# A change to a kernel

A Trainium2 kernel in Tile for eight cores. Each change is traced through the code before it is run; then its result is given, and at the end why.

## The inputs

From the reference program:

~~~python
D_MODEL = 1024
BATCH = 1
SEQ = 1024
DEPTH = 1
PLE_DIM = 256
MIX_WIDTH = D_MODEL
POOL_WIDTH = MIX_WIDTH // 2
POOL_WINDOWS = (2, 4, 8, 16)
N_POOL_GROUPS = len(POOL_WINDOWS)
POOL_GROUP = POOL_WIDTH // N_POOL_GROUPS
HEAD_DIM = 64
ATTN_WIDTH = MIX_WIDTH - POOL_WIDTH
N_Q_HEADS = ATTN_WIDTH // HEAD_DIM
N_KV_HEADS = 2
GQA_GROUP = N_Q_HEADS // N_KV_HEADS
KV_WIDTH = N_KV_HEADS * HEAD_DIM
IN_WIDTH = POOL_WIDTH + ATTN_WIDTH + 2 * KV_WIDTH
WINDOW = 128
BLOCK = 128
D_FF = 4 * D_MODEL
LN_EPS = 1e-5
DEEPNORM_ALPHA = (2 * DEPTH) ** 0.25
DEEPNORM_BETA = (8 * DEPTH) ** -0.25
NEG_INF = -1e30
kernel_name = "hymba_pool_swa_deepnorm_layer"
_drawn_inputs = setup_float32
def setup_float32(seed: int = 0) -> dict:
    key = jax.random.key(0)
    ks = jax.random.split(key, 16)
    f32 = jnp.float32
    def nrm(k, shape, std):
        return jax.random.normal(k, shape, f32) * std
    return {
        "x": nrm(ks[0], (BATCH, SEQ, D_MODEL), 1.0),
        "p": nrm(ks[1], (DEPTH, BATCH, SEQ, PLE_DIM), 1.0),
        "w_in": nrm(ks[2], (DEPTH, D_MODEL, IN_WIDTH), D_MODEL ** -0.5),
        "w_pool": nrm(ks[3], (DEPTH, N_POOL_GROUPS, POOL_GROUP, POOL_GROUP), POOL_GROUP ** -0.5),
        "pool_scale": 1.0 + nrm(ks[4], (DEPTH, POOL_WIDTH), 0.1),
        "attn_sinks": nrm(ks[5], (DEPTH, N_Q_HEADS), 0.5),
        "w_out": nrm(ks[6], (DEPTH, MIX_WIDTH, D_MODEL), MIX_WIDTH ** -0.5 * DEEPNORM_BETA),
        "ln1_g": 1.0 + nrm(ks[7], (DEPTH, D_MODEL), 0.05),
        "ln1_b": nrm(ks[8], (DEPTH, D_MODEL), 0.02),
        "w_ff1": nrm(ks[9], (DEPTH, D_MODEL, D_FF), D_MODEL ** -0.5),
        "w_ff2": nrm(ks[10], (DEPTH, D_FF, D_MODEL), D_FF ** -0.5 * DEEPNORM_BETA),
        "ln2_g": 1.0 + nrm(ks[11], (DEPTH, D_MODEL), 0.05),
        "ln2_b": nrm(ks[12], (DEPTH, D_MODEL), 0.02),
        "w_ple": nrm(ks[13], (DEPTH, PLE_DIM, D_MODEL), PLE_DIM ** -0.5),
        "w_ple_gate": nrm(ks[14], (DEPTH, D_MODEL, D_MODEL), D_MODEL ** -0.5),
        "b_ple_gate": nrm(ks[15], (DEPTH, D_MODEL), 0.02),
    }
def setup_float32(seed=0):
    import zlib
    import numpy as np
    out = dict(_drawn_inputs(seed))
    spreads = {}
    factors = {'attn_sinks': 8.0, 'ln1_b': 3.163, 'ln2_b': 3.22, 'b_ple_gate': 8.0}
    for name, (base, spread) in spreads.items():
        noise = np.random.default_rng([zlib.crc32(name.encode()), seed]).standard_normal(out[name].shape)
        drawn = base * np.exp(spread * noise) if base else spread * noise
        out[name] = __import__('jax').numpy.asarray(drawn.astype(out[name].dtype))
    for name, factor in factors.items():
        out[name] = (out[name] * factor).astype(out[name].dtype)
    return out
def setup_inputs():
    return {k: jnp.asarray(v).astype(jnp.bfloat16) for k, v in setup_float32(0).items()}
~~~

## The kernel

This version passes the check below.

~~~python
import contextlib
import ml_dtypes
import numpy as np
import concourse.bass as bass
from concourse import mybir
from concourse.libnrt import (
    PhysicalAddress,
    get_dma_mask_from_physical,
    logical_to_physical_core_id,
)
BF = mybir.dt.bfloat16
F32 = mybir.dt.float32
ALU = mybir.AluOpType
ACTF = mybir.ActivationFunctionType
AX = mybir.AxisListType
ENG = mybir.EngineType
ALPHA = 2.0 ** 0.25
EPS = 1e-5
WINDOWS = (2, 4, 8, 16)
CHUNKS = (4, 4)
SPLIT = ((0, 80), (80, 48))
BIG = 1.0e32
def input_shard_spec():
    return {
        "p": (None, None, ("core_a", "core_b", "hbm"), None),
        "w_ff1": (None, None, "hbm"),
        "w_ff2": (None, "hbm", None),
    }
def _tables():
    q = np.arange(128)[:, None]
    k = np.arange(256)[None, :]
    dist = (q + 128 - k).astype(np.float64)
    ok = (dist >= 0) & (dist < 128)
    t1 = np.zeros((8, 128, 256), np.float64)
    rec = np.zeros((8, 66), np.float32)
    for r in range(8):
        pos = r * 128 - 128 + k
        t1[r] = np.where(ok & (pos >= 0), dist, BIG)
        t = r * 128 + np.arange(16)
        for g, w in enumerate(WINDOWS):
            rec[r, 16 * g : 16 * g + 16] = 1.0 / np.minimum(t + 1, w)
        rec[r, 64] = float(r > 0)
    t1 = t1.astype(ml_dtypes.bfloat16).view(np.uint16)
    rec = np.ascontiguousarray(np.broadcast_to(rec[:, None, :], (8, 128, 66))).view(np.uint16)
    return np.concatenate([t1, rec], axis=2).view(ml_dtypes.bfloat16)
def kernel(tc, ins, outs):
    nc = tc.nc
    out = outs[0]
    x = ins["x"][0]
    groups = [list(range(8))]
    t1_d = nc.inline_tensor(_tables(), name="band_tab")
    with (
        tc.tile_pool(name="w", bufs=1) as wp,
        tc.tile_pool(name="a", bufs=1) as ap_,
        tc.tile_pool(name="ps", bufs=8, space=bass.MemoryType.PSUM) as pp,
        contextlib.ExitStack() as fstack,
        tc.manual_schedule(engines={ENG.PE, ENG.Activation, ENG.DVE, ENG.SP, ENG.Pool}),
    ):
        fp_ = fstack.enter_context(tc.tile_pool(name="f", bufs=1))
        def fb(shape, dt, name):
            return fp_.tile(shape, dt, name=name)
        def sb(shape, dt, name):
            return ap_.tile(shape, dt, name=name)
        def bank(shape=(128, 512), dt=F32, name="bk"):
            return pp.tile(list(shape), dt, name=name, tag="bk")
        nc.scalar.preload_act_table_set("natural_log_exp_and_others")
        zz = sb([128, 512], BF, "zz")
        nc.vector.memset(zz[:], 0.0)
        ident = sb([128, 128], BF, "ident")
        nc.gpsimd.memset(ident[:], 0.0)
        nc.gpsimd.affine_select(
            out=ident[:], in_=ident[:], pattern=[[-1, 128]], compare_op=ALU.not_equal, fill=1.0, base=0,
            channel_multiplier=1,
        )
        gat = [sb([n, 7, 1024], BF, f"gat{i}") for i, (_, n) in enumerate(SPLIT)]
        sink16 = sb([128, 8], BF, "sink16")
        nc.gpsimd.dma_start(sink16[:], ins["attn_sinks"][0].partition_broadcast(128))
        vrow = fb([44, 128], BF, "vrow")
        for i, n in enumerate(["ln1_g", "ln1_b", "ln2_g", "ln2_b"]):
            nc.gpsimd.dma_start(vrow[8 * i : 8 * i + 8, :], ins[n][0].rearrange("(k p) -> k p", p=128))
        nc.gpsimd.dma_start(vrow[32:36, :], ins["pool_scale"][0].rearrange("(k p) -> k p", p=128))
        brow = sb([80, 1024], BF, "brow")
        prow = sb([128, 256], BF, "prow")
        nc.gpsimd.dma_start(prow[:], ins["p"][0, 0])
        kTp = fb([128, 2, 2, 256], BF, "kTp")
        nc.gpsimd.memset(kTp[:], 0.0)
        ones = sb([128, 128], BF, "ones")
        nc.gpsimd.memset(ones[:], 1.0 / 1024.0)
        epst = sb([128, 1], F32, "epst")
        nc.gpsimd.memset(epst[:], EPS)
        hP = sb([128, 8, 128], BF, "hP")
        crow = sb([16, 8, 128], BF, "crow")
        prc = [sb([128, 8, n], BF, f"prc{i}") for i, (_, n) in enumerate(SPLIT)]
        cstack = contextlib.ExitStack()
        cc = cstack.enter_context(
            tc.collective(
                replica_groups=groups, shared_outs=[hP[:], prc[0][:], prc[1][:], gat[0][:], gat[1][:]], sems=5 + sum(CHUNKS)
            )
        )
        def pair_send(dst, src, sem, after=None):
            for arm in tc.SwitchCoreId([ENG.Pool], n=128):
                me = int(arm) % 128
                peer = PhysicalAddress.from_phys(me ^ 1)
                cc.remote_dma(
                    dst, src, remote_sem=sem, pid=peer.pnc, routing_id=peer.rid,
                    dma_engine_mask=get_dma_mask_from_physical(me, me ^ 1),
                )
            if after is not None:
                after()
            cc.wait_inc(sem, 16, acquire=[dst])
        wsrc = ins["w_in"][0].rearrange("(k p) n -> p k n", p=128)
        wkv = fb([128, 8, 256], BF, "wkv")
        nc.sync.dma_start(wkv[:], wsrc[:, :, 1024:1280])
        sp_pid = nc.partition_id(engines=[ENG.SP, ENG.Activation])
        nc.scalar.dma_start(vrow[36:44, :], ins["b_ple_gate"][0].rearrange("(k p) -> k p", p=128))
        xo = fb([128, 1024], BF, "xo")
        xh = fb([128, 1024], BF, "xh")
        nc.sync.dma_start(xo[:], x[bass.ds(sp_pid * 128, 128), :])
        nc.sync.dma_start(xh[:], x[bass.ds(((sp_pid + 7) % 8) * 128, 128), :])
        wq = [fb([128, 8, 256], BF, f"wq{jj}") for jj in range(2)]
        nc.sync.dma_start(wq[0][:], wsrc[:, :, 512:768])
        tab = fb([128, 388], BF, "tab")
        nc.sync.dma_start(tab[:], t1_d[bass.ds(sp_pid, 1), :, :].squeeze(0))
        dmt = tab[:, 0:256]
        recs = tab[:, 256:384].bitcast(F32).rearrange("p (g t) -> p g t", g=4)
        flag = tab[:, 384:386].bitcast(F32)
        nc.sync.dma_start(wq[1][:], wsrc[:, :, 768:1024])
        wu = fb([128, 8, 512], BF, "wu")
        nc.sync.dma_start(wu[:], wsrc[:, :, 0:512])
        wpool = wp.tile([128, 4, 128], BF, name="wpool")
        nc.sync.dma_start(wpool[:], ins["w_pool"][0].rearrange("g c d -> c g d"))
        wos = ins["w_out"][0]
        wo = [wp.tile([128, 4, 1024], BF, name=f"wo{i}") for i in range(2)]
        for i in (1, 0):
            nc.sync.dma_start(wo[i][:], wos[512 * i : 512 * i + 512, :].rearrange("(k p) n -> p k n", p=128))
        wpl = wp.tile([128, 2, 1024], BF, name="wpl")
        nc.sync.dma_start(wpl[:], ins["w_ple"][0].rearrange("(k p) n -> p k n", p=128))
        wgv = ins["w_ple_gate"][0].rearrange("(k p) n -> p k n", p=128)
        w1s = ins["w_ff1"][0].rearrange("(k p) n -> p k n", p=128)
        w1 = [[wp.tile([128, 2, 1024], BF, name=f"w1_{h}_{i}") for i in range(4)] for h in range(2)]
        def w1_load(h, i):
            nc.sync.dma_start(w1[h][i][:], w1s[:, 2 * i : 2 * i + 2, 1024 * h : 1024 * h + 1024])
        for h, i in ((0, 0), (0, 1), (0, 2), (0, 3), (1, 0)):
            w1_load(h, i)
        for k in range(2):
            nc.sync.dma_start(w1[1][1][:, k : k + 1, :], w1s[:, 2 + k : 3 + k, 1024:2048])
        w2s = ins["w_ff2"][0].rearrange("(k p) n -> p k n", p=128)
        w2 = [wp.tile([128, 16, 256], BF, name=f"w2_{i}") for i in range(4)]
        wg = wp.tile([128, 8, 1024], BF, name="wg")
        def warm(n, wk=None):
            wk = wk or bank(name="wk")
            for _ in range(n):
                nc.tensor.matmul(wk[:], zz[:, 0:128], zz[:], start=True, stop=True)
        warm(9)
        sid = fb([128, 8, 128], BF, "sid")
        for h in range(8):
            nc.vector.tensor_scalar_mul(sid[:, h, :], ident[:], -(2.0 ** -(h + 1)))
        xT = sb([128, 8, 256], BF, "xT")
        vt = fb([128, 2, 128], BF, "vt")
        def xpose(half, src):
            ts = slice(128 * half, 128 * half + 128)
            for c in range(2):
                tp = bank((128, 4, 128), BF, "tp")
                for k in range(4):
                    kk = 4 * c + k
                    nc.tensor.transpose(tp[:, k, :], src[:, 128 * kk : 128 * kk + 128], ident[:])
                if c:
                    nc.scalar.activation(xT[:, 4:8, ts], tp[:], ACTF.Copy)
                else:
                    nc.vector.tensor_copy(xT[:, 0:4, ts], tp[:])
        def vproj(h):
            for k in range(8):
                nc.tensor.matmul(
                    bkv[:, h, :], xT[:, k, 128 * h : 128 * h + 128], wkv[:, k, 128:256],
                    start=(k == 0), stop=(k == 7),
                )
        def kproj(h):
            ts = slice(128 * h, 128 * h + 128)
            bkk = bank((128, 128), F32, "bkk")
            for k in range(8):
                nc.tensor.matmul(bkk[:], wkv[:, k, 0:128], xT[:, k, ts], start=(k == 0), stop=(k == 7))
            return bkk
        def kcopy(h, bkk):
            ts = slice(128 * h, 128 * h + 128)
            for kv in range(2):
                for a in range(2):
                    src = bkk[64 * kv : 64 * kv + 64, :]
                    dst = kTp[64 * a : 64 * a + 64, kv, a, ts]
                    if h:
                        nc.scalar.activation(dst, src, ACTF.Copy)
                    else:
                        nc.vector.tensor_copy(dst, src)
        sk = sb([128, 4, 2], F32, "sk")
        nc.vector.tensor_copy(sk[:], sink16[:].rearrange("p (j g) -> p j g", g=2))
        nsk = sb([128, 4, 2], F32, "nsk")
        nc.vector.tensor_scalar_mul(nsk[:], sk[:], -1.0)
        nm = sb([128, 4, 2], F32, "nm")
        P = [fb([128, 2, 2, 256], BF, f"P{jj}") for jj in range(2)]
        den = sb([128, 4, 2], F32, "den")
        snk = sb([128, 4, 2], F32, "snk")
        rinv = sb([128, 4, 2], F32, "rinv")
        PT = [fb([128, 2, 2, 2, 128], BF, f"PT{jj}") for jj in range(2)]
        qT = [fb([128, 2, 128], BF, f"qT{jj}") for jj in range(2)]
        mixA = [sb([128, 2, 128], BF, f"mixA{jj}") for jj in range(2)]
        mixP = [sb([128, 2, 128], BF, f"mixP{jj}") for jj in range(2)]
        wgf = wg[:].rearrange("p k n -> p (k n)").bitcast(F32)
        us, *ws = [wgf[:, 576 * i : 576 * i + 576].rearrange("p (g t) -> p g t", g=4) for i in range(5)]
        dS = wgf[:, 2880:3392].rearrange("p (g t) -> p g t", g=4)
        vT = sb([128, 44], F32, "vT")
        dT = fb([128, 4, 128], BF, "dT")
        scs = []
        def qproj(jj):
            bkq = bank((128, 2, 128), F32, "bkq")
            for a in range(2):
                j = 2 * jj + a
                for k in range(8):
                    nc.tensor.matmul(
                        bkq[:, a, :], wq[jj][:, k, 128 * a : 128 * a + 128], xT[:, k, 128:256],
                        start=(k == 0), stop=(k == 7),
                    )
            return bkq
        def qcopy(jj, bkq):
            nc.scalar.activation(qT[jj][:], bkq[:], ACTF.Copy, scale=0.125)
        def sbias(jj):
            for j in (2 * jj, 2 * jj + 1):
                sc = bank((128, 2, 256), F32, "sc")
                for g in range(2):
                    nc.tensor.matmul(
                        sc[:, g, :], sid[:, 2 * j + g, :], dmt, start=(g == 0), stop=False, skip_group_check=True
                    )
                scs.append(sc)
        def scores(jj):
            for a in range(2):
                nc.tensor.matmul(
                    scs[2 * jj + a][:], qT[jj][:, a, :], kTp[:, jj], start=False, stop=True, skip_group_check=True
                )
        def smax_max(j):
            nc.vector.tensor_reduce(nm[:, j, :], scs[j][:], axis=AX.X, op=ALU.max, negate=True)
            nc.vector.tensor_tensor(nm[:, j, :], nm[:, j, :], nsk[:, j, :], op=ALU.min)
        def smax_exp(j, gs=(0, 1)):
            for g in gs:
                nc.scalar.activation(
                    P[j // 2][:, j % 2, g, :], scs[j][:, g, :], ACTF.Exp, bias=nm[:, j, g : g + 1],
                    accum_out=den[:, j, g : g + 1],
                )
        def smax_sink(jj):
            js = slice(2 * jj, 2 * jj + 2)
            nc.vector.tensor_add(snk[:, js, :], sk[:, js, :], nm[:, js, :])
            nc.scalar.activation(snk[:, js, :], snk[:, js, :], ACTF.Exp)
        def smax_den(js):
            nc.vector.tensor_add(den[:, js, :], den[:, js, :], snk[:, js, :])
        def smax_rinv(js):
            nc.vector.reciprocal(rinv[:, js, :], den[:, js, :])
        def smax_scale(j, gs=(0, 1)):
            for g in gs:
                nc.vector.tensor_scalar_mul(P[j // 2][:, j % 2, g, :], P[j // 2][:, j % 2, g, :], rinv[:, j, g : g + 1])
        def ptrans(jj, engs):
            for h in range(2):
                tp = bank((128, 2, 2, 128), BF, "tpP")
                for a in range(2):
                    for g in range(2):
                        nc.tensor.transpose(tp[:, g, a, :], P[jj][:, a, g, 128 * h : 128 * h + 128], ident[:])
                if engs[h]:
                    nc.scalar.activation(PT[jj][:, h], tp[:], ACTF.Copy)
                else:
                    nc.vector.tensor_copy(PT[jj][:, h], tp[:])
        def attv(jj):
            av = bank((128, 2, 128), F32, "av")
            for h in range(2):
                for g in range(2):
                    nc.tensor.matmul(
                        av[64 * g : 64 * g + 64], vt[:, h, 64 * jj : 64 * jj + 64], PT[jj][:, h, g],
                        start=(h == 0), stop=(h == 1), skip_group_check=True,
                    )
            nc.scalar.activation(mixA[jj][:], av[:], ACTF.Copy)
        def uproj(c):
            bu = bank((128, 2, 144), F32, "bu")
            for g in range(2):
                gg = 2 * c + g
                for k in range(8):
                    nc.tensor.matmul(
                        bu[:, g, :], wu[:, k, 128 * gg : 128 * gg + 128], xT[:, k, 112:256],
                        start=(k == 0), stop=(k == 7),
                    )
            return bu
        def ucopy(c, bu):
            gs = slice(2 * c, 2 * c + 2)
            nc.scalar.activation(us[:, gs, 0:16], bu[:, :, 0:16], ACTF.Copy, scale=flag)
            nc.scalar.activation(us[:, gs, 16:144], bu[:, :, 16:144], ACTF.Copy)
        def wsum(c, eng):
            src = us
            for i in range(4):
                lo = max(2 * c, i)
                if lo >= 2 * c + 2:
                    break
                n, f = 1 << i, 2 << i
                gs = slice(lo, 2 * c + 2)
                eng.tensor_tensor(
                    ws[i][:, gs, f:144], src[:, gs, f:144], src[:, gs, f - n : 144 - n], op=ALU.add
                )
                src = ws[i]
        def pooled(c):
            for g in (2 * c, 2 * c + 1):
                nc.vector.scalar_tensor_tensor(
                    dT[:, g, 16:128], ws[g][:, g, 32:144], 1.0 / WINDOWS[g], us[:, g, 32:144],
                    op0=ALU.mult, op1=ALU.subtract,
                )
                nc.vector.tensor_mul(dS[:, g, 0:16], ws[g][:, g, 16:32], recs[:, g, :])
            gs = slice(2 * c, 2 * c + 2)
            nc.vector.tensor_sub(dT[:, gs, 0:16], dS[:, gs, 0:16], us[:, gs, 16:32])
        def ymix(c):
            yps = [bank((128, 128), F32, "yp") for _ in range(2)]
            for g in range(2):
                nc.tensor.matmul(yps[g][:], wpool[:, 2 * c + g, :], dT[:, 2 * c + g, :], start=True, stop=True)
            for g in range(2):
                sc_ap = vT[:, 32 + 2 * c + g : 33 + 2 * c + g]
                if c and g:
                    nc.vector.tensor_scalar_mul(mixP[c][:, g, :], yps[g][:], sc_ap)
                else:
                    nc.scalar.activation(mixP[c][:, g, :], yps[g][:], ACTF.Copy, scale=sc_ap)
        xpose(1, xo)
        xpose(0, xh)
        bk1 = kproj(1)
        kcopy(1, bk1)
        bk0 = kproj(0)
        kcopy(0, bk0)
        bq0 = qproj(0)
        qcopy(0, bq0)
        sbias(0)
        scores(0)
        smax_max(0)
        smax_exp(0, (0,))
        bq1 = qproj(1)
        qcopy(1, bq1)
        smax_exp(0, (1,))
        smax_max(1)
        smax_exp(1)
        smax_sink(0)
        sbias(1)
        tpv = bank((128, 44), BF, "tpv")
        nc.tensor.transpose(tpv[:], vrow[:], ident[0:44, 0:44])
        scores(1)
        bkv = bank((128, 2, 128), F32, "bkv")
        vproj(1)
        vproj(0)
        nc.vector.tensor_copy(vT[:], tpv[:])
        smax_max(2)
        smax_exp(2)
        smax_max(3)
        smax_sink(1)
        smax_exp(3)
        smax_den(slice(0, 2))
        smax_rinv(slice(0, 2))
        smax_scale(0)
        smax_den(slice(2, 3))
        smax_scale(1, (0,))
        smax_rinv(slice(2, 3))
        smax_scale(1, (1,))
        smax_den(slice(3, 4))
        smax_scale(2, (0,))
        smax_rinv(slice(3, 4))
        smax_scale(2, (1,))
        bu1 = uproj(1)
        ucopy(1, bu1)
        wsum(1, nc.gpsimd)
        smax_scale(3)
        nc.scalar.activation(vt[:], bkv[:], ACTF.Copy)
        bu0 = uproj(0)
        ucopy(0, bu0)
        ptrans(0, (0, 1))
        ptrans(1, (0, 0))
        wsum(0, nc.vector)
        pooled(0)
        attv(0)
        attv(1)
        pooled(1)
        gx = sb([128, 8, 82], BF, "gx")
        def ln_banks(n):
            return [bank((128, n), F32, "st") for _ in range(2)]
        def ln_stats(st, rs, i, ks):
            for k in ks:
                nc.tensor.matmul(st[i][:], ones[:], rs[:, k, i, :], start=(k == 0), stop=(k == 7))
        def ln_m2(st, n, tag):
            m2 = sb([128, n], F32, "m2" + tag)
            nc.scalar.activation(m2[:], st[0][:], ACTF.Square)
            return m2
        def ln_mu(st, n, tag):
            mus = [sb([16, n], BF, f"mus{i}" + tag) for i in range(2)]
            nc.vector.tensor_scalar_mul(mus[0][:], st[0][0:16, :], e01[:, 0:1])
            return mus
        def ln_var(st, m2, n, tag):
            V = sb([128, n], F32, "V" + tag)
            nc.vector.tensor_sub(V[:], st[1][:], m2[:])
            return V
        def ln_rstd(V, n, tag):
            A = sb([128, n], F32, "A" + tag)
            L = sb([128, n], F32, "L" + tag)
            nc.scalar.activation(L[:], V[:], ACTF.Ln, bias=epst[:])
            nc.scalar.activation(A[:], L[:], ACTF.Exp, scale=-0.5)
            return A
        def ln_sub(st, n, rs, t, ks):
            nc.vector.tensor_sub(
                t[:, ks, :], rs[:, ks, 0, :], st[0][:].unsqueeze(1).broadcast_to([128, ks.stop - ks.start, n])
            )
        rs1 = sb([128, 8, 2, 128], BF, "rs1")
        yos = [bank((128, 2, 128), F32, "yo") for _ in range(5)]
        yob = [(d // 2, d % 2) for d in range(7)] + [(4, 0)]
        def yo_mm(d, ks):
            for i in ks:
                src, w = (mixA, wo[1]) if i < 4 else (mixP, wo[0])
                nc.tensor.matmul(
                    yos[yob[d][0]][:, yob[d][1], :], w[:, i % 4, 128 * d : 128 * d + 128], src[(i % 4) // 2][:, i % 2, :],
                    start=(i == 0 and yob[d][1] == 0), stop=(i == 7), skip_group_check=True,
                )
        for i in (0, 2):
            for d in range(8):
                yo_mm(d, (i, i + 1))
            ymix(i // 2)
        for d in range(6):
            yo_mm(d, (4, 5))
        for ds in ((0, 1), (2, 3), (4, 5), (6,), (7,)):
            for d in ds:
                yo_mm(d, (6, 7) if d < 6 else (4, 5, 6, 7))
            yo = yos[yob[ds[0]][0]]
            s = slice(ds[0], ds[-1] + 1)
            nc.vector.scalar_tensor_tensor(
                rs1[:, s, 0, :], xT[:, s, 128:256], ALPHA, yo[:, 0 : len(ds), :], op0=ALU.mult, op1=ALU.add
            )
            nc.scalar.activation(rs1[:, s, 1, :], rs1[:, s, 0, :], ACTF.Square)
        fstack.close()
        lp_ = fstack.enter_context(tc.tile_pool(name="l", bufs=1, reuse_waits="tile"))
        h1 = sb([128, 8, 128], BF, "h1")
        tb1 = sb([128, 8, 128], BF, "tb1")
        st1 = ln_banks(128)
        for i, ks in ((0, range(6)), (1, range(2)), (0, range(6, 8)), (1, range(2, 8))):
            ln_stats(st1, rs1, i, ks)
        m21 = ln_m2(st1, 128, "1")
        pT = sb([128, 2, 128], BF, "pT")
        tpp = bank((128, 2, 128), BF, "tpp")
        for k in range(2):
            nc.tensor.transpose(tpp[:, k, :], prow[:, 128 * k : 128 * k + 128], ident[:])
        nc.scalar.activation(pT[:], tpp[:], ACTF.Copy)
        V1 = ln_var(st1, m21, 128, "1")
        for i in range(2):
            nc.gpsimd.tensor_copy(gx[:, :, 80 + i], vT[:, 16 + 8 * i : 24 + 8 * i])
        ple = lp_.tile([128, 8, 128], BF, name="ple")
        bps = []
        for c in range(2):
            bp = bank((128, 4, 128), F32, "bp")
            for d in range(4):
                for k in range(2):
                    nc.tensor.matmul(
                        bp[:, d, :], wpl[:, k, 512 * c + 128 * d : 512 * c + 128 * d + 128], pT[:, k, :],
                        start=(k == 0), stop=(k == 1),
                    )
            bps.append(bp)
        ln_sub(st1, 128, rs1, tb1, slice(0, 4))
        A1 = ln_rstd(V1, 128, "1")
        ln_sub(st1, 128, rs1, tb1, slice(4, 6))
        def h1_mul(k):
            nc.vector.tensor_mul(tb1[:, k, :], tb1[:, k, :], A1[:])
        def h1_aff(k):
            if k in (2, 4, 6):
                nc.scalar.activation(
                    h1[:, k, :], tb1[:, k, :], ACTF.Identity, scale=vT[:, k : k + 1], bias=vT[:, 8 + k : 9 + k]
                )
            else:
                nc.vector.tensor_scalar(
                    h1[:, k, :], tb1[:, k, :], vT[:, k : k + 1], vT[:, 8 + k : 9 + k], op0=ALU.mult, op1=ALU.add
                )
        h1_mul(0)
        h1_aff(0)
        h1_mul(1)
        for k in range(2, 8):
            h1_mul(k)
            h1_aff(k - 1)
            if k == 3:
                ln_sub(st1, 128, rs1, tb1, slice(6, 8))
        h1_aff(7)
        for c in range(2):
            nc.scalar.activation(ple[:, 4 * c : 4 * c + 4, :], bps[c][:], ACTF.Copy)
        pair_send(hP[:], h1[:], cc.sems[0], lambda: nc.gpsimd.memset(w1[1][2][:, 0, 0:1], 0.0))
        e01 = sb([16, 2], F32, "e01")
        for i in range(2):
            nc.vector.tensor_reduce(
                e01[:, i : i + 1], ident[0:16, 8 * i : 8 * i + 8], axis=AX.X, op=ALU.add, negate=(i == 0)
            )
        m16 = sb([16, 8], BF, "m16")
        nc.vector.tensor_add(m16[:], ident[0:16, 0:8], ident[0:16, 8:16])
        gdi = sb([128, 8, 128], BF, "gdi")
        for k in range(8):
            nc.vector.tensor_scalar_mul(gdi[:, k, :], ident[:], vT[:, 16 + k : 17 + k])
        for i in (2, 3):
            w1_load(1, i)
        for i in range(4):
            nc.sync.dma_start(w2[i][:], w2s[:, :, 256 * i : 256 * i + 256])
        nc.sync.dma_start(brow[:], ins["ln2_b"][0].partition_broadcast(80))
        nc.sync.dma_start(wg[:, 0:4, :], wgv[:, 0:4, :])
        if True:
            def ff1_banks():
                return [bank((128, 4, 128), F32, "f1") for _ in range(2)]
            def ff1_mm(bks, src, h, k, f):
                nc.tensor.matmul(
                    bks[f // 4][:, f % 4, :], w1[h][k // 2][:, k % 2, 128 * f : 128 * f + 128], src[:, k, :],
                    start=(k == 0 and f % 4 == 0), stop=(k == 7), skip_group_check=True,
                )
            def ff1_evac(bks, HT, r, h, b):
                s = slice(8 * h + 4 * b, 8 * h + 4 * b + 4)
                nc.scalar.activation(r[:, s, :], bks[b][:], ACTF.Relu)
                nc.vector.tensor_mul(HT[:, s, :], r[:, s, :], r[:, s, :])
            def ff1_partner(h):
                bks = ff1_banks()
                for b in range(2):
                    for f in range(4 * b, 4 * b + 4):
                        for k in range(8):
                            ff1_mm(bks, hP, h, k, f)
                    ff1_evac(bks, Hp, rp, h, b)
            Ho = lp_.tile([128, 16, 128], BF, name="Ho")
            Hp = lp_.tile([128, 16, 128], BF, name="Hp")
            ro_, rp = [lp_.tile([128, 16, 128], BF, name=f"rl{i}") for i in range(2)]
            bo0 = ff1_banks()
            for k in range(8):
                for f in range(8):
                    ff1_mm(bo0, h1, 0, k, f)
            for b in range(2):
                ff1_evac(bo0, Ho, ro_, 0, b)
            bo1 = ff1_banks()
            for k in range(4):
                for f in range(8):
                    ff1_mm(bo1, h1, 1, k, f)
            ff1_partner(0)
            for k in range(4, 8):
                for f in range(8):
                    ff1_mm(bo1, h1, 1, k, f)
            for b in range(2):
                ff1_evac(bo1, Ho, ro_, 1, b)
            ff1_partner(1)
            def ff2_banks(X):
                return [bank((128, 4, SPLIT[X][1]), F32, "f2") for _ in range(2)]
            def loc(d, per):
                return (4, 0) if per == 2 and d == 7 else (d // per, d % per)
            def ff2(bks, HT, X, ds, split=16, per=4):
                order = sorted(((d, k) for d in ds for k in range(16)), key=lambda dk: (dk[1] // split, dk))
                for d, k in order:
                    b, o = loc(d, per)
                    nc.tensor.matmul(
                        bks[b][:, o, :], w2[d // 2][:, k, 128 * (d % 2) : 128 * (d % 2) + 128],
                        HT[:, k, SPLIT[X][0] : sum(SPLIT[X])],
                        start=(k == 0 and o == 0), stop=(k == 15), skip_group_check=True,
                    )
            def pair(shape, dt, name):
                return [lp_.tile([n if s == "n" else s for s in shape], dt, name=f"{name}{i}")
                        for i, (_, n) in enumerate(SPLIT)]
            part = pair([128, 8, "n"], BF, "part")
            res = pair(["n", 1024], BF, "res")
            rs2 = pair([128, 8, 2, "n"], BF, "rs2")
            tb2 = pair([128, 8, "n"], BF, "tb2")
            h2 = pair([128, 8, "n"], BF, "h2")
            sg = pair([128, 8, "n"], BF, "sg")
            ga = pair([128, 8, "n"], F32, "ga")
            def send(X):
                after = None if X else lambda: nc.gpsimd.memset(wg[:, 4:8:2, 0:1], 0.0)
                pair_send(prc[X][:], part[X][:], cc.sems[1 + X], after)
                if X == 0:
                    for k in (4, 6):
                        nc.sync.dma_start(wg[:, k : k + 2, :], wgv[:, k : k + 2, :])
            def pevac(X, bks, c):
                s = slice(4 * c, 4 * c + 4)
                nc.vector.scalar_tensor_tensor(
                    part[X][:, s, :], hP[:, s, SPLIT[X][0] : sum(SPLIT[X])], ALPHA, bks[c][:], op0=ALU.mult, op1=ALU.add
                )
            def own(X, bks, b, per=4, n=2):
                d = b * n
                s = slice(d, d + n)
                b, o = loc(d, per)
                nc.vector.tensor_add(rs2[X][:, s, 0, :], prc[X][:, s, :], bks[b][:, o : o + n, :])
                nc.scalar.activation(rs2[X][:, s, 1, :], rs2[X][:, s, 0, :], ACTF.Square)
            rg = lp_.tile([128, 8, 48], BF, name="rg")
            bvb = sb([128, 8], F32, "bvb")
            ccol = sb([128, 2, 8], BF, "ccol")
            c16 = sb([16, 128], BF, "c16")
            def fold(dst, src, k, eng):
                g = vT[:, 16 + k : 17 + k]
                if eng:
                    nc.scalar.activation(dst, src, ACTF.Copy, scale=g)
                else:
                    nc.vector.tensor_scalar_mul(dst, src, g)
            def gcols(bg, c):
                s = slice(4 * c, 4 * c + 4)
                nc.vector.tensor_add(bvb[:, s], bg[c][:, :, 81], vT[:, 36 + 4 * c : 40 + 4 * c])
                nc.vector.tensor_copy(ccol[:, 0, s], bg[c][:, :, 80])
                nc.vector.tensor_copy(ccol[:, 1, s], bvb[:, s])
            def crows():
                cr = bank((16, 128), BF, "cr")
                nc.tensor.transpose(cr[:], ccol[:].rearrange("p i d -> p (i d)"), ident[:])
                nc.vector.tensor_copy(c16[:], cr[:])
                nc.gpsimd.tensor_mul(
                    crow[:], c16[:].unsqueeze(1).broadcast_to([16, 8, 128]), m16[:].unsqueeze(2).broadcast_to([16, 8, 128])
                )
            def gate_banks(n):
                return [bank((128, 4, n), F32, "bg") for _ in range(2)]
            def gate(bg, src, ks, stop):
                for k in ks:
                    for d in range(8):
                        nc.tensor.matmul(
                            bg[d // 4][:, d % 4, :], wg[:, k, 128 * d : 128 * d + 128], src[:, k, :],
                            start=(k == 0 and d % 4 == 0), stop=(stop and k == 7), skip_group_check=True,
                        )
            def gate_bias(X, bg, mus, last):
                for d in range(8):
                    nc.tensor.matmul(
                        bg[d // 4][:, d % 4, :], crow[:, d, :], mus[:],
                        start=False, stop=last, skip_group_check=True,
                    )
            def center(X, st):
                for b in range(2):
                    ln_sub(st, SPLIT[X][1], rs2[X], tb2[X], slice(4 * b, 4 * b + 4))
            def scale(X, A, c):
                s = slice(4 * c, 4 * c + 4)
                (nc.gpsimd if X else nc.vector).tensor_mul(
                    tb2[X][:, s, :], tb2[X][:, s, :], A[:].unsqueeze(1).broadcast_to([128, 4, SPLIT[X][1]])
                )
            def gscale(bg, A, c):
                s = slice(4 * c, 4 * c + 4)
                nc.vector.tensor_mul(ga[0][:, s, :], bg[c][:, :, 0:80], A[:].unsqueeze(1).broadcast_to([128, 4, 80]))
                for d in range(4 * c, 4 * c + 4):
                    nc.scalar.activation(sg[0][:, d, :], ga[0][:, d, :], ACTF.Sigmoid, bias=bvb[:, d : d + 1])
            def gmul(X, c):
                s = slice(4 * c, 4 * c + 4)
                nc.vector.tensor_mul(sg[X][:, s, :], sg[X][:, s, :], ple[:, s, SPLIT[X][0] : sum(SPLIT[X])])
            def gadd(X, c):
                s = slice(4 * c, 4 * c + 4)
                nc.vector.tensor_add(sg[X][:, s, :], sg[X][:, s, :], h2[X][:, s, :])
            def gexp(X, bg, A, s):
                c, n = s.start // 4, s.stop - s.start
                o = slice(s.start % 4, s.start % 4 + n)
                nc.vector.tensor_mul(
                    ga[X][:, s, :], bg[c][:, o, :], A[:].unsqueeze(1).broadcast_to([128, n, SPLIT[X][1]])
                )
                nc.scalar.activation(sg[X][:, s, :], ga[X][:, s, :], ACTF.Sigmoid)
            def gsig(X, s):
                nc.vector.tensor_mul(sg[X][:, s, :], sg[X][:, s, :], ple[:, s, SPLIT[X][0] : sum(SPLIT[X])])
            def rows(X, c):
                ro = bank((SPLIT[X][1], 512), BF, "ro")
                for d in range(4):
                    nc.tensor.transpose(ro[:, 128 * d : 128 * d + 128], sg[X][:, 4 * c + d, :], ident[:])
                cs = slice(512 * c, 512 * c + 512)
                nc.vector.tensor_add(res[X][:, cs], ro[:], brow[:, cs])
            def fevac(X, q, ro):
                cs = slice(256 * q, 256 * q + 256)
                nc.vector.tensor_add(res[X][:, cs], ro[:], brow[0:48, cs])
            def frow(X, q, ro, src, rhs, last):
                for d in range(2):
                    nc.tensor.matmul(
                        ro[:, 128 * d : 128 * d + 128], src[X][:, 2 * q + d, :], rhs(2 * q + d),
                        start=(not last and d == 0), stop=last, skip_group_check=True,
                    )
            def gather(X):
                cols = [slice(w * c, w * c + w) for w in [1024 // CHUNKS[X]] for c in range(CHUNKS[X])]
                sems = [cc.sems[5 + CHUNKS[0] * X + c] for c in range(CHUNKS[X])]
                done = cc.sems[3 + X]
                for arm in tc.SwitchCoreId([ENG.Pool], n=256):
                    me = int(arm) % 128
                    lg = arm.logical
                    r = lg % 8
                    tgt = logical_to_physical_core_id(lg - r, arm.node_id_4, trn_type="TRN2")
                    if r:
                        dst = PhysicalAddress.from_phys(tgt)
                        assert dst.rid == arm.pa.rid
                        mask = get_dma_mask_from_physical(me, tgt)
                        eng = [e for e in range(16) if mask >> e & 1][:8]
                        for cs, sem in zip(cols, sems):
                            cc.remote_dma(
                                gat[X][:, r - 1, cs], res[X][:, cs], remote_sem=sem, local_sem=done, pid=dst.pnc,
                                routing_id=dst.rid, dma_engine_mask=sum(1 << e for e in eng),
                            )
                        cc.wait_inc(done, 8 * len(cols), acquire_for_writing=[res[X][:]])
                    else:
                        for cs, sem in zip(cols, sems):
                            cc.wait_inc(sem, 56, acquire=[gat[X][:, :, cs]])
            def store(X):
                w = 1024 // CHUNKS[X]
                p0, n = SPLIT[X]
                with tc.If(sp_pid == 0):
                    (nc.scalar if X else nc.sync).dma_start(out[0, p0 : p0 + n, :], res[X][:])
                    for c in range(CHUNKS[X]):
                        cs = slice(w * c, w * c + w)
                        nc.sync.dma_start(
                            out[0, 128:1024, :].rearrange("(r p) n -> p r n", p=128)[p0 : p0 + n, :, cs],
                            gat[X][:, :, cs],
                        )
            b0 = ff2_banks(0)
            ff2(b0, Hp, 0, range(0, 4), split=12)
            pevac(0, b0, 0)
            ff2(b0, Hp, 0, range(4, 6))
            b1 = ff2_banks(0)
            ff2(b1, Ho, 0, range(0, 2))
            ff2(b0, Hp, 0, range(6, 8))
            pevac(0, b0, 1)
            send(0)
            ff2(b1, Ho, 0, range(2, 8))
            for b in range(4):
                own(0, b1, b)
            b2 = ff2_banks(1)
            ff2(b2, Hp, 1, range(0, 2))
            stA = ln_banks(80)
            for i in range(2):
                ln_stats(stA, rs2[0], i, range(8))
            m2A = ln_m2(stA, 80, "20")
            VA = ln_var(stA, m2A, 80, "20")
            ff2(b2, Hp, 1, range(2, 8))
            AA = ln_rstd(VA, 80, "20")
            ln_sub(stA, 80, rs2[0], tb2[0], slice(0, 4))
            ln_sub(stA, 80, rs2[0], tb2[0], slice(4, 8))
            for k in range(8):
                if k == 3:
                    pevac(1, b2, 0)
                fold(gx[:, k, 0:80], tb2[0][:, k, :], k, k in (2, 4, 6))
            pevac(1, b2, 1)
            nc.scalar.preload_act_table_set("sigmoid_and_others")
            send(1)
            for c in range(2):
                s = slice(4 * c, 4 * c + 4)
                nc.vector.tensor_mul(h2[0][:, s, :], gx[:, s, 0:80], AA[:].unsqueeze(1).broadcast_to([128, 4, 80]))
            bgA = gate_banks(82)
            gate(bgA, gx, range(8), True)
            for c in range(2):
                gcols(bgA, c)
                gscale(bgA, AA, c)
            b3 = [bank((128, 2, SPLIT[1][1]), F32, "f2") for _ in range(5)]
            ff2(b3, Ho, 1, range(0, 2), per=2)
            crows()
            ff2(b3, Ho, 1, range(2, 6), per=2)
            own(1, b3, 0, 2)
            for k in range(2):
                fold(rg[:, k, :], rs2[1][:, k, 0, :], k, 0)
            for c in range(2):
                gmul(0, c)
                gadd(0, c)
            nc.scalar.preload_act_table_set("natural_log_exp_and_others")
            for b in (1, 2):
                own(1, b3, b, 2)
            for k in range(2, 6):
                fold(rg[:, k, :], rs2[1][:, k, 0, :], k, 0)
            for d in (6, 7):
                ff2(b3, Ho, 1, (d,), per=2)
                own(1, b3, d, 2, 1)
            for k in range(6, 8):
                fold(rg[:, k, :], rs2[1][:, k, 0, :], k, 1)
            for c in range(2):
                rows(0, c)
            gather(0)
            store(0)
            bgB = gate_banks(48)
            stB = ln_banks(48)
            for i in range(2):
                ln_stats(stB, rs2[1], i, range(8))
            gate(bgB, rg, range(8), False)
            m2B = ln_m2(stB, 48, "21")
            VB = ln_var(stB, m2B, 48, "21")
            VsB = sb([16, 48], F32, "VsB")
            nc.vector.tensor_scalar(VsB[:], VB[0:16, :], EPS, e01[:, 1:2], op0=ALU.add, op1=ALU.mult)
            musB = ln_mu(stB, 48, "21")
            ln_sub(stB, 48, rs2[1], tb2[1], slice(0, 4))
            AB = ln_rstd(VB, 48, "21")
            nc.vector.tensor_mul(musB[1][:], VsB[:], AB[0:16, :])
            nc.vector.tensor_add(musB[1][:], musB[1][:], musB[0][:])
            ln_sub(stB, 48, rs2[1], tb2[1], slice(4, 8))
            nc.scalar.preload_act_table_set("sigmoid_and_others")
            gate_bias(1, bgB, musB[1], True)
            ros = [bank((48, 256), F32, "ro") for _ in range(4)]
            pcs = (slice(0, 2), slice(2, 4), slice(4, 8))
            for c in range(2):
                scale(1, AB, c)
            for p in pcs:
                gexp(1, bgB, AB, p)
            for p in pcs[:2]:
                gsig(1, p)
            for q in range(4):
                frow(1, q, ros[q], tb2, lambda d: gdi[:, d, :], False)
            for q in range(4):
                if q == 1:
                    gsig(1, pcs[2])
                frow(1, q, ros[q], sg, lambda d: ident[:], True)
                fevac(1, q, ros[q])
            gather(1)
            store(1)
            cstack.close()
~~~

## The check

Each version is built for the chip and then run in the instruction-level simulator with its race detector on. The run must end, and the outputs must be finite and agree with the reference within bounds. A version can fail by a data race, a semaphore race, a deadlock, NaN or inf, wrong values, a read of memory that it has not written, or a refusal by the build. The simulator fills memory that was never written with NaN and refuses most reads of bytes that still belong to an earlier tile. Tile gives a tile its slot at its first write; tiles of one tag take their slots in the order in which the code first writes them, while other ready work may be reordered; a deadlock over slots is found when the kernel is built.

## Change 1, to the kernel above

~~~diff
--- before.py
+++ after.py
@@ -729,8 +729,9 @@
                 gscale(bgA, AA, c)
             b3 = [bank((128, 2, SPLIT[1][1]), F32, "f2") for _ in range(5)]
             ff2(b3, Ho, 1, range(0, 2), per=2)
+            ff2(b3, Ho, 1, range(2, 4), per=2)
             crows()
-            ff2(b3, Ho, 1, range(2, 6), per=2)
+            ff2(b3, Ho, 1, range(4, 6), per=2)
             own(1, b3, 0, 2)
             for k in range(2):
                 fold(rg[:, k, :], rs2[1][:, k, 0, :], k, 0)
@@ -740,15 +741,13 @@
             nc.scalar.preload_act_table_set("natural_log_exp_and_others")
             for b in (1, 2):
                 own(1, b3, b, 2)
-            for k in range(2, 6):
-                fold(rg[:, k, :], rs2[1][:, k, 0, :], k, 0)
             for d in (6, 7):
                 ff2(b3, Ho, 1, (d,), per=2)
                 own(1, b3, d, 2, 1)
-            for k in range(6, 8):
-                fold(rg[:, k, :], rs2[1][:, k, 0, :], k, 1)
             for c in range(2):
                 rows(0, c)
+            for k in range(2, 6):
+                fold(rg[:, k, :], rs2[1][:, k, 0, :], k, 0)
             gather(0)
             store(0)
             bgB = gate_banks(48)
@@ -757,6 +756,8 @@
                 ln_stats(stB, rs2[1], i, range(8))
             gate(bgB, rg, range(8), False)
             m2B = ln_m2(stB, 48, "21")
+            for k in range(6, 8):
+                fold(rg[:, k, :], rs2[1][:, k, 0, :], k, 1)
             VB = ln_var(stB, m2B, 48, "21")
             VsB = sb([16, 48], F32, "VsB")
             nc.vector.tensor_scalar(VsB[:], VB[0:16, :], EPS, e01[:, 1:2], op0=ALU.add, op1=ALU.mult)
~~~

### Trace

1. Hunks in order.
 - Hunk 1: `ff2(b3, Ho, 1, range(2, 6), per=2)` is split, and d = 2, 3 move ahead of `crows()`. It touches `b3[1]`, `b3[2]`, the `cr` bank, tag `bk`, and the PE order.
 - Hunk 2: the folds for k = 2..5 move from before the d = 6, 7 matmuls to after `rows(0, c)`. The folds for k = 6, 7 leave their place after `own(1, b3, d, 2, 1)`. It touches `rg`, the DVE order and the ACT order.
 - Hunk 3: the folds for k = 6, 7 reappear after `m2B = ln_m2(...)`, hence after `gate(bgB, rg, range(8), False)`. It touches `rg[:, 6:8, :]` and the ACT order.
 - No shape, semaphore or pool changes.

2. Hunk 1, indices. With per=2, `loc` gives (d // 2, d % 2) up to d = 6 and (4, 0) for d = 7. So d = 2, 3 use `b3[1]` offsets 0, 1 and d = 4, 5 use `b3[2]`. The key is `(dk[1] // split, dk)` with split=16 and k in 0..15, so its first part is always 0 and the order is d, then k. The old call ran 2, 3, 4, 5; the two new calls run 2, 3 then 4, 5. `start=(k == 0 and o == 0)` therefore still fires once per bank, at d = 2 and at d = 4. Accumulation is unchanged.

3. Hunk 1, slots. Can the new first-write order starve `cr`? First writes now run bgA (2), `b3[0]`, `b3[1]`, `cr`, `b3[2]`, `b3[3]`, `b3[4]`. Even with nothing released among these, that is 2 + 5 + 1 = 8, equal to `bufs=8`. The older `b2` and `stA` banks have last readers `pevac(1, b2, 1)` and `ln_sub(stA, ...)`, both written earlier on DVE than this code. `cr` needs `ccol`, written by `gcols`, which stands above `crows()`. No wait points forward, so no cycle forms here.

4. Hunk 2, folds k = 2..5. `fold(rg[:, k, :], rs2[1][:, k, 0, :], k, 0)` runs on DVE. Its source rows 2..5 come from `own(1, b3, b, 2)` with b = 1, 2: b = 1 covers d 2, 3 and b = 2 covers d 4, 5, and both still stand above. On DVE the folds now sit behind the two adds in `rows`. Those wait for PE transposes of `sg[0]`, finished by `gadd(0, c)` earlier on DVE. PE has nothing before those transposes that waits on these folds. The folds still precede `gate(bgB, ...)`, so the gate's k = 2..5 reads have a producer. This move closes.

5. Hunk 3, folds k = 6, 7. Who writes `rg[:, 6, :]` and `rg[:, 7, :]` before the gate reads them? The writers of `rg` in the printed code are the folds only:
 - k = 0, 1 after `own(1, b3, 0, 2)`;
 - k = 2..5 after `rows`;
 - k = 6, 7 after `ln_m2`.
 The tile is `rg = lp_.tile([128, 8, 48], BF, name="rg")`, 8 × 48 × 2 = 768 bytes per partition, with no memset. Rows 6 and 7 are bytes 576 to 767.

6. Run `gate(bgB, rg, range(8), False)` by hand. At k = 0, d = 0 the operand is `rg[:, 0, :]`, written. At k = 3 it is `rg[:, 3, :]`, written by the moved DVE fold. At k = 6, d = 0 it is `src[:, 6, :]`, bytes 576..671, with no write traced so far. At k = 7, d = 7 it is bytes 672..767, also unwritten. So 16 of the 64 matmuls read unwritten bytes.

7. Could dependency tracking make PE wait for the later folds? The tracker follows accesses in the order written: the matmul's read comes first, so the edge it gets is write-after-read, and the folds wait for the matmuls. With `tc.manual_schedule` naming PE and Activation, nothing printed hoists a later write ahead of an earlier read. The Trainium skill's TensorE page says matmuls start and complete in program order, so k = 6 simply follows k = 5.

8. Is that a race or a hang instead? The read and the late write are ordered by that edge, so no race. ACT holds the folds until PE finishes the gate; PE's gate needs nothing from those folds, so nothing cycles. `VB` on DVE needs `m2B`, which stands before the folds on ACT. The fault is the read itself. `lp_` opens after `fstack.close()`, so those bytes are either never written or belonged to a tile of the closed pool.

9. Weighing. Hunk 1 and the k = 2..5 move hold. The k = 6, 7 move makes the gate read unwritten `rg` rows on every schedule. Expected first failure: the read of unwritten or stale-tile memory is refused at the k = 6 matmul. NaN reaching `bgB` is the downstream alternative, should the read itself be let through.

Verdict before the run: it reads memory that it has not written, or goes out of bounds (chance of passing: 2 in 100).

### Result

The version read memory that it had not written, or went out of bounds.

~~~text
concourse.bass_interp.WorkerFailure: Worker process crashed during simulation: 5 (exit code 1), 6 (exit code 1)
Worker 5 raised RuntimeError: Attempt to read data for sbuf tensor rg_1100 (id: 96) accessed memory that's potentially conflicting with
- dT_229 (line 61, id: 65)
(The other workers' errors are in this exception's `raised`, and on stderr.)
~~~

## Trying a fix

Steps 5 and 6 found this: `rg_1100` is `rg`, whose rows 6 and 7 the gate reads before their folds, as workers 5 and 6 hit. `dT_229` is the closed `fp_` pool's `dT`, still owning those bytes. The folds must precede `gate(bgB, ...)`; hunk 3's placement is the fault.

~~~diff
--- before.py
+++ after.py
@@ -755,8 +755,8 @@
             for i in range(2):
                 ln_stats(stB, rs2[1], i, range(8))
+            for k in range(6, 8):
+                fold(rg[:, k, :], rs2[1][:, k, 0, :], k, 1)
             gate(bgB, rg, range(8), False)
             m2B = ln_m2(stB, 48, "21")
-            for k in range(6, 8):
-                fold(rg[:, k, :], rs2[1][:, k, 0, :], k, 1)
             VB = ln_var(stB, m2B, 48, "21")
             VsB = sb([16, 48], F32, "VsB")
~~~

All 8 rows of `rg` are then written before the gate. The two ACT folds need only `own` at d = 6 and 7 and `vT`, all earlier, so PE waiting on them closes no cycle. The order of first writes to PSUM banks is unchanged, and hunk 1 and the moved folds for k = 2 to 5 stay. The remaining risk is a second fault in those moves, which the read hid; the orders traced make that unlikely. Chance of passing: 95 in 100.

The patched version passed the check.

The run confirms that all eight rows of `rg` now have writers ahead of the gate; the patched version was not run on a chip. It cures the fault. It gives up hunk 3's place for the k = 6, 7 folds after `ln_m2`, but keeps them after `rows(0, c)` and `store(0)`. Another place, not run: the folds between `gate(bgB, rg, range(6), False)` and `gate(bgB, rg, range(6, 8), False)`. "as workers 5 and 6 hit" goes too far: the printed text is worker 5's. Hunks 1 and 2 were never run alone.

## Why change 1 failed

The deciding rule is the check's stated one: most reads of bytes that still belong to an earlier tile are refused, and the gate matmul's read of `rg` is one of them. Tile dependencies follow the written order, so a later fold waits for the read instead of feeding it. In the passing kernel these folds stood before `rows(0, c)`, hence before the gate.

On a chip the same program order would multiply `wg` rows by leftover bytes and add the products into `bgB`, giving wrong gates for the last 48 tokens of each core's block; not run.

The trace in hindsight. Steps 5 and 6 decided it: they listed the writers of `rg` and found rows 6 and 7 unwritten at the gate. Recounted, 768 bytes, offsets 576 to 767 and 16 of 64 matmuls all hold.

Step 3 says "2 + 5 + 1 = 8" covers the new slot order "Even with nothing released among these"; the sum is right.

Step 8 left open whether the bytes were "either never written or belonged to a tile of the closed pool"; the message shows that it was the second. Step 9's alternative, NaN reaching `bgB`, is settled too: the read itself was refused. Step 7 relied on "nothing printed" hoisting a later write ahead of an earlier read; the result agrees with it. The new orders of steps 2 to 4 also stand in the patched version, which passed.

To carry over. When a change moves a write of part of a tile past other code, list every reader of that part between the old place and the new one, including loops over the whole tile such as `range(8)`.
